# A change to a kernel

A Trainium2 kernel in Tile for eight cores. Each change is traced through the code before it is run; then its result is given, and at the end why.

## The inputs

From the reference program:

~~~python
D_MODEL = 1024
BATCH = 1
SEQ = 512
DEPTH = 4
CHUNK = 64
N_META = 16
N_MIXERS = 3
N_POOL_LAYERS = (DEPTH + 2) // 3
N_DIFF_LAYERS = (DEPTH + 1) // 3
N_CONV_LAYERS = DEPTH // 3
POOL_WINDOWS = (2, 4, 8, 16)
POOL_GROUP = D_MODEL // len(POOL_WINDOWS)
DA_HEADS = 8
DA_HEAD_DIM = D_MODEL // (2 * DA_HEADS)
Q_BLOCK = 128
REL_BUCKETS = 32
REL_MAX_DIST = 128
CONV_WIDTH = 31
FFN_HIDDEN = ((8 * D_MODEL + 3 * 256 - 1) // (3 * 256)) * 256
RMS_EPS = 1e-6
LN_EPS = 1e-5
SUBLN_EPS = 1e-5
kernel_name = 'hybrid_pool_diffattn_conformer_trunk'
_drawn_inputs = setup_float32
def setup_float32(seed: int = 0) -> dict:
    key = jax.random.key(0)
    ks = jax.random.split(key, 32)
    D, F = D_MODEL, FFN_HIDDEN
    return {
        'x': _normal(ks[0], (BATCH, SEQ, D), 1.0),
        'meta_tokens': _normal(ks[1], (N_META, D), 1.0),
        'norm_mix_g': 1.0 + _normal(ks[2], (DEPTH, D), 0.05),
        'norm_ffn_g': 1.0 + _normal(ks[3], (DEPTH, D), 0.05),
        'final_norm_g': 1.0 + _normal(ks[4], (D,), 0.05),
        'rel_bias_table': _normal(ks[5], (REL_BUCKETS, DA_HEADS), 0.5),
        'pool_w': _normal(ks[6], (N_POOL_LAYERS, len(POOL_WINDOWS), POOL_GROUP, POOL_GROUP), POOL_GROUP ** -0.5),
        'pool_b': _normal(ks[7], (N_POOL_LAYERS, D), 0.02),
        'pool_scale': 0.5 + _normal(ks[8], (N_POOL_LAYERS, D), 0.05),
        'attn_w_qkv': _normal(ks[9], (N_DIFF_LAYERS, D, 3 * D), D ** -0.5),
        'attn_w_o': _normal(ks[10], (N_DIFF_LAYERS, D, D), D ** -0.5),
        'attn_lambda_q1': _normal(ks[11], (N_DIFF_LAYERS, DA_HEAD_DIM), 0.1),
        'attn_lambda_k1': _normal(ks[12], (N_DIFF_LAYERS, DA_HEAD_DIM), 0.1),
        'attn_lambda_q2': _normal(ks[13], (N_DIFF_LAYERS, DA_HEAD_DIM), 0.1),
        'attn_lambda_k2': _normal(ks[14], (N_DIFF_LAYERS, DA_HEAD_DIM), 0.1),
        'attn_subln_g': 1.0 + _normal(ks[15], (N_DIFF_LAYERS, 2 * DA_HEAD_DIM), 0.05),
        'conv_w_in': _normal(ks[16], (N_CONV_LAYERS, D, 2 * D), D ** -0.5),
        'conv_b_in': _normal(ks[17], (N_CONV_LAYERS, 2 * D), 0.02),
        'conv_dw_w': _normal(ks[18], (N_CONV_LAYERS, CONV_WIDTH, D), CONV_WIDTH ** -0.5),
        'conv_dw_b': _normal(ks[19], (N_CONV_LAYERS, D), 0.02),
        'conv_ln_g': 1.0 + _normal(ks[20], (N_CONV_LAYERS, D), 0.05),
        'conv_ln_b': _normal(ks[21], (N_CONV_LAYERS, D), 0.02),
        'conv_w_out': _normal(ks[22], (N_CONV_LAYERS, D, D), D ** -0.5),
        'conv_b_out': _normal(ks[23], (N_CONV_LAYERS, D), 0.02),
        'ffn_w_gate': _normal(ks[24], (DEPTH, D, F), D ** -0.5),
        'ffn_w_up': _normal(ks[25], (DEPTH, D, F), D ** -0.5),
        'ffn_w_down': _normal(ks[26], (DEPTH, F, D), F ** -0.5),
    }
def setup_float32(seed=0):
    import zlib
    import numpy as np
    out = dict(_drawn_inputs(seed))
    spreads = {}
    factors = {'conv_b_in': 6.062, 'conv_dw_b': 3.624, 'conv_ln_b': 6.416, 'conv_b_out': 4.35}
    for name, (base, spread) in spreads.items():
        noise = np.random.default_rng([zlib.crc32(name.encode()), seed]).standard_normal(out[name].shape)
        drawn = base * np.exp(spread * noise) if base else spread * noise
        out[name] = __import__('jax').numpy.asarray(drawn.astype(out[name].dtype))
    for name, factor in factors.items():
        out[name] = (out[name] * factor).astype(out[name].dtype)
    return out
def setup_inputs():
    return {k: jnp.asarray(v).astype(jnp.bfloat16) for k, v in setup_float32(0).items()}
~~~

## The kernel

This version passes the check below.

~~~python
import math
import numpy as np
import ml_dtypes
import concourse.bass as bass
from concourse import mybir
AF = mybir.ActivationFunctionType
OP = mybir.AluOpType
AX = mybir.AxisListType
BF = mybir.dt.bfloat16
F32 = mybir.dt.float32
I32 = mybir.dt.int32
GROUPS = [list(range(8))]
EIGHT = ("core_a", "core_b", "hbm")
D = 1024
HID = 352
HP = 384
WINS = (2, 4, 8, 16)
LAM_INIT = 0.8 - 0.6 * math.exp(-0.3)
HALO = 15
LEAD = 3.0
STREAMS = (("A", 18, 0), ("B", 16, 144), ("C", 16, 272), ("D", 16, 400))
KT = [(0, 16), (16, 128), (144, 128), (272, 128), (400, 128)]
A0, A1, A2 = 1.8766170975431378, -1.2521378448162193, 0.3755209388266804
B1, B0 = A1 / A2, A0 / A2
MAGIC = float(0x5F3759DF)
def input_shard_spec():
    return {
        "ffn_w_gate": (None, None, EIGHT),
        "ffn_w_up": (None, None, EIGHT),
        "ffn_w_down": (None, EIGHT, None),
        "rel_bias_table": (None, EIGHT),
        "conv_dw_w": (None, None, EIGHT),
        "conv_dw_b": (None, EIGHT),
        "attn_w_o": (None, EIGHT, None),
    }
def _bucket(rel):
    n = abs(rel)
    off = 16 if rel > 0 else 0
    if n < 8:
        return off + n
    edges = (8, 12, 16, 23, 32, 46, 64, 91)
    return off + 7 + sum(n >= e for e in edges)
def _pool_matrices():
    g1 = np.zeros((8, 80, 5 * 34), np.float32)
    g2 = np.zeros((62, 2, 5, 16), np.float32)
    p3 = np.zeros((8, 33, 4, 18), np.float32)
    for s in range(8):
        a = np.zeros((80, 5, 18), np.float32)
        b = np.zeros((80, 5, 16), np.float32)
        start = max(18 * s - 31, 0)
        for t in range(18):
            g = 18 * s + t
            def row(tok):
                return tok if tok < 16 else 16 + tok - 16 - start
            for w, win in enumerate(WINS):
                cnt = min(g + 1, win)
                for tok in range(g - cnt + 1, g + 1):
                    a[row(tok), w, t] += 1.0 / cnt
                    p3[s, tok - 18 * s + HALO, w, t] += 1.0 / cnt
                a[row(g), w, t] -= 1.0
                p3[s, t + HALO, w, t] -= 1.0
            a[row(g), 4, t] = 1.0
        for t in range(16):
            for w, win in enumerate(WINS):
                for k in range(win):
                    b[49 + t + HALO - k, w, t] += 1.0 / win
                b[49 + t + HALO, w, t] -= 1.0
            b[49 + t + HALO, 4, t] = 1.0
        g1[s, :, :90] = a.reshape(80, 90)
        g1[s, :, 90:] = b.reshape(80, 80)
    for i in range(2):
        for t in range(16):
            r = 31 * i + t + HALO
            for w, win in enumerate(WINS):
                for k in range(win):
                    g2[r - k, i, w, t] += 1.0 / win
                g2[r, i, w, t] -= 1.0
            g2[r, i, 4, t] = 1.0
    return g1.reshape(640, 170), g2.reshape(62, 160), p3.reshape(264, 72)
C_ID, C_J, C_ONE, C_MROW, C_NEG, C_EPS = 0, 128, 256, 384, 512, 576
C_S18, C_S16, C_G2, C_ONE2, C_W = 832, 976, 1104, 1264, 1392
def _consts():
    b16 = ml_dtypes.bfloat16
    g1, g2, p3 = _pool_matrices()
    c = np.zeros((128, C_W), np.float32)
    c[:, C_ID:C_ID + 128] = np.eye(128)
    c[:, C_J:C_J + 128] = np.eye(128)[::-1]
    c[:, C_ONE:C_ONE + 128] = 1.0 / D
    c[0, C_MROW:C_MROW + 64] = 1.0
    c[0, C_NEG:C_NEG + 64] = -1e30
    for i, eps in enumerate((1e-6, 1e-5)):
        hi = np.float32(np.float32(eps).astype(b16))
        c[0, C_EPS + 128 * i:C_EPS + 128 * i + 128] = hi
        c[1, C_EPS + 128 * i:C_EPS + 128 * i + 128] = np.float32(eps) - hi
    for d in range(8):
        c[d, C_S18 + d * 18:C_S18 + (d + 1) * 18] = 1.0
        c[d, C_S16 + d * 16:C_S16 + (d + 1) * 16] = 1.0
    c[0:62, C_G2:C_G2 + 160] = g2
    c[0:2, C_ONE2:C_ONE2 + 128] = 1.0
    oh = np.zeros((32, 656), np.float32)
    for i in range(655):
        oh[_bucket(i - 527), i] = 1.0
    return c.astype(b16), oh.astype(b16), g1.astype(b16), p3.astype(b16)
class Stream:
    pass
def kernel(tc, ins, outs):
    from contextlib import ExitStack
    with ExitStack() as es:
        _body(es, tc, tc.nc, ins, outs[0])
def _body(es, tc, nc, ins, out):
    V, S, P, T = nc.vector, nc.scalar, nc.gpsimd, nc.tensor
    const = es.enter_context(tc.sbuf_pool(name="const", bufs=1))
    wpool = es.enter_context(tc.sbuf_pool(name="weights", bufs=1))
    work = es.enter_context(tc.sbuf_pool(name="work", bufs=1))
    psum = es.enter_context(tc.psum_pool(name="psum", bufs=1))
    def mmtile(name, dtype=F32):
        return psum.tile([128, 512 if dtype == F32 else 1024], dtype, name=name, tag="mm", bufs=8)
    pid = nc.sync.partition_id()
    c_np, oh_np, g1_np, p3_np = _consts()
    c_d = nc.inline_tensor(c_np, name="cc_c")
    oh_d = nc.inline_tensor(oh_np, name="oh_c")
    g1_d = nc.inline_tensor(g1_np, name="g1_c")
    p3_d = nc.inline_tensor(p3_np, name="p3_c")
    wgu = [wpool.tile([128, 8, 2, HP], BF, name=f"wgu{l}", tag=f"wgu{l % 3}") for l in range(3)]
    wd = [wpool.tile([128, 3, D], BF, name=f"wd{l}", tag=f"wd{l % 3}") for l in range(3)]
    wqkv = wpool.tile([128, 8, 384], BF, name="wqkv")
    wo = wpool.tile([128, D], BF, name="wo")
    wcin = wpool.tile([128, 8, 256], BF, name="wcin")
    pw = [wpool.tile([128, 8, 256], BF, name=f"pw{l}") for l in range(2)]
    cst = const.tile([128, C_W], BF, name="cst")
    warm = const.tile([128, 1], F32, name="warm")
    V.memset(warm[:], 0.0)
    x2 = ins["x"][0]
    early = wpool.tile([128, 8, D], BF, name="early", tag="wcout")
    X1, X2 = early[0:80, 0, :], early[0:62, 1, :]
    nc.scalar.dma_start(out=X1[0:16, :], in_=ins["meta_tokens"][:, :])
    S.activation(warm[:], warm[:], AF.Exp)
    xs_a = nc.s_assert_within(pid * 18 - ((pid + 7) >> 3) * 18 - ((pid + 6) >> 3) * 13, 0, 95)
    G1 = const.tile([80, 170], BF, name="G1")
    vecE = const.tile([128, 128], BF, name="vecE")
    vecL = const.tile([128, 128], BF, name="vecL")
    V.memset(vecE[:], 0.0)
    V.memset(vecL[:], 0.0)
    bo8 = const.tile([8, 3, 128], BF, name="bo8")
    rows8 = "l (r p) -> (l r) p"
    nc.sync.dma_start(out=X1[16:49, :], in_=x2[bass.ds(xs_a, 33), :])
    nc.sync.dma_start(out=X1[49:80, :], in_=x2[bass.ds(pid * 16 + 113, 31), :])
    nc.scalar.dma_start(out=cst[:], in_=c_d[:, :])
    nc.sync.dma_start(out=G1[:], in_=g1_d[bass.ds(pid * 80, 80), :])
    for r0, x0 in ((0, 241), (31, 369)):
        nc.sync.dma_start(out=X2[r0:r0 + 31, :], in_=x2[bass.ds(pid * 16 + x0, 31), :])
    nc.sync.dma_start(out=vecE[0:32, :], in_=ins["norm_mix_g"][:, :].rearrange(rows8, p=128))
    nc.sync.dma_start(out=vecE[32:64, :], in_=ins["norm_ffn_g"][:, :].rearrange(rows8, p=128))
    nc.sync.dma_start(out=vecE[64:72, :], in_=ins["final_norm_g"][:].rearrange("(r p) -> r p", p=128))
    nc.sync.dma_start(out=vecE[72:88, :], in_=ins["pool_scale"][:, :].rearrange(rows8, p=128))
    nc.sync.dma_start(out=pw[0][:], in_=ins["pool_w"][0].rearrange("g (k p) d -> p (g k) d", p=128))
    nc.sync.dma_start(out=bo8[:, 0:2, :], in_=ins["pool_b"][:, :].rearrange("l (r p) -> r l p", p=128))
    def ffn_loads(l):
        g = lambda: ins["ffn_w_gate"][l].rearrange("(c p) n -> p c n", p=128)
        u = lambda: ins["ffn_w_up"][l].rearrange("(c p) n -> p c n", p=128)
        d = ins["ffn_w_down"][l]
        yield wgu[l][:, :, 0, 0:HID], g()
        yield wgu[l][:, :, 1, 0:HID], u()
        yield wd[l][:, 0:2, :], d[0:256, :].rearrange("(c p) n -> p c n", p=128)
        yield wd[l][0:96, 2, :], d[256:352, :]
    for l in range(3):
        P.memset(wgu[l][:, :, :, HID:HP], 0.0)
        P.memset(wd[l][96:128, 2, :], 0.0)
    for o, i in ffn_loads(0):
        nc.sync.dma_start(out=o, in_=i)
    for i in range(3):
        nc.sync.dma_start(
            out=wqkv[:, :, 128 * i:128 * i + 128],
            in_=ins["attn_w_qkv"][0][:, bass.ds(pid * 128 + 1024 * i, 128)].rearrange("(c p) n -> p c n", p=128))
    oh = const.tile([32, 656], BF, name="oh")
    nc.sync.dma_start(out=oh[:], in_=oh_d[:, :])
    tab = const.tile([32, 1], BF, name="tab")
    nc.sync.dma_start(out=tab[:], in_=ins["rel_bias_table"][:, :])
    lamv = const.tile([128, 4, 64], BF, name="lamv")
    P3A = const.tile([33, 72], BF, name="P3A")
    def later_loads():
        yield [(lamv[:, i, :], ins["attn_lambda_" + nm][:, :].partition_broadcast(128))
               for i, nm in enumerate(("q1", "k1", "q2", "k2"))]
        yield [(wo[:], ins["attn_w_o"][0]), (vecL[48:49, :], ins["attn_subln_g"][:, :]),
               (vecL[0:8, :], ins["conv_ln_g"][:, :].rearrange(rows8, p=128)),
               (vecL[8:16, :], ins["conv_ln_b"][:, :].rearrange(rows8, p=128)),
               (vecL[16:47, :], ins["conv_dw_w"][0]),
               (vecL[47:48, :], ins["conv_dw_b"][:, :])]
        yield [(bo8[:, 2, :], ins["conv_b_out"][0].rearrange("(r p) -> r p", p=128)),
               (vecL[49:50, :], ins["conv_b_in"][:, bass.ds(pid * 128, 128)]),
               (vecL[50:51, :], ins["conv_b_in"][:, bass.ds(pid * 128 + 1024, 128)])]
        late["vec"] = True
        for x in ffn_loads(1):
            yield [x]
        for i in range(2):
            yield [(wcin[:, :, 128 * i:128 * i + 128],
                    ins["conv_w_in"][0][:, bass.ds(pid * 128 + 1024 * i, 128)].rearrange("(c p) n -> p c n", p=128))]
        wcout = wpool.tile([128, 8, D], BF, name="wcout", tag="wcout")
        late["wcout"] = wcout
        for c in range(0, 8, 2):
            yield [(wcout[:, c:c + 2, :], ins["conv_w_out"][0][128 * c:128 * c + 256, :].rearrange("(c p) n -> p c n", p=128))]
        for x in ffn_loads(2):
            yield [x]
        wgu.append(wpool.tile([128, 8, 2, HP], BF, name="wgu3", tag="wgu0"))
        wd.append(wpool.tile([128, 3, D], BF, name="wd3", tag="wd0"))
        V.memset(wgu[3][:, :, :, HID:HP], 0.0)
        V.memset(wd[3][96:128, 2, :], 0.0)
        yield [(pw[1][:], ins["pool_w"][1].rearrange("g (k p) d -> p (g k) d", p=128)), (P3A[:], p3_d[bass.ds(pid * 33, 33), :])]
        for x in ffn_loads(3):
            yield [x]
    late = {}
    loads = later_loads()
    def pump(ap):
        for k, (o, i) in enumerate(next(loads, [])):
            if k == 0:
                first = o
                while len(first.shape) > 2:
                    first = first[:, 0]
                V.tensor_copy(out=first[0:1, 0:1], in_=ap)
            nc.sync.dma_start(out=o, in_=i)
    ident = cst[:, C_ID:C_ID + 128]
    J = cst[:, C_J:C_J + 128]
    ones = cst[:, C_ONE:C_ONE + 128]
    def rsq(v, shape, tag):
        p, n = shape
        t = [work.tile([128, n], F32, name=f"r{i}_" + tag, tag=f"r{i}_" + tag, bufs=1)[:p, :] for i in range(3)]
        y0, a, b = t
        V.tensor_scalar(out=y0.bitcast(I32), in0=v.bitcast(I32), scalar1=-0.5, scalar2=MAGIC, op0=OP.mult, op1=OP.add)
        V.tensor_tensor(out=a, in0=v, in1=y0, op=OP.mult)
        V.tensor_tensor(out=b, in0=a, in1=y0, op=OP.mult)
        V.scalar_tensor_tensor(out=a, in0=b, scalar=B1, in1=b, op0=OP.add, op1=OP.mult)
        V.scalar_tensor_tensor(out=b, in0=a, scalar=B0, in1=y0, op0=OP.add, op1=OP.mult)
        return b
    gT = const.tile([128, 88], F32, name="gT")
    gL = const.tile([128, 51], F32, name="gL")
    extra = const.tile([128, 8], F32, name="extra")
    lam_neg = const.tile([128, 1], F32, name="lam_neg")
    diag = const.tile([128, 31, 128], BF, name="diag")
    H = const.tile([128, 528], BF, name="H")
    def setup_early():
        tp = mmtile("tpv", BF)
        T.transpose(tp[:, 0:128], vecE[:], ident)
        V.tensor_scalar(out=gT[:, 0:72], in0=tp[:, 0:72], scalar1=A2, scalar2=None, op0=OP.mult)
        V.tensor_copy(out=gT[:, 72:88], in_=tp[:, 72:88])
    def setup_bias():
        gv = const.tile([1, 656], BF, name="gv")
        for a, b in ((0, 512), (512, 656)):
            ps = mmtile("gvps")
            T.matmul(ps[0:1, 0:b - a], tab[:], oh[:, a:b], start=True, stop=True)
            V.tensor_copy(out=gv[:, a:b], in_=ps[0:1, 0:b - a])
        gd = nc.dram_tensor("bias_line", [656], BF)
        nc.sync.dma_start(out=gd[:].unsqueeze(0), in_=gv[:])
        nc.sync.dma_start(out=H[:], in_=bass.AP(gd, 0, [[1, 128], [1, 528]]))
    def setup_late():
        tp = mmtile("tpv", BF)
        T.transpose(tp[:, 0:128], vecL[:], ident)
        V.tensor_copy(out=gL[:], in_=tp[:, 0:51])
        V.tensor_scalar(out=gL[:, 0:8], in0=gL[:, 0:8], scalar1=A2, scalar2=None, op0=OP.mult)
        V.tensor_scalar(out=gL[:, 16:47], in0=gL[:, 16:47], scalar1=0.5, scalar2=None, op0=OP.mult)
        V.tensor_scalar(out=extra[:, 0:1], in0=gL[:, 48:49], scalar1=(1.0 - LAM_INIT) * A2, scalar2=None, op0=OP.mult)
        V.tensor_scalar(out=extra[:, 1:2], in0=gL[:, 50:51], scalar1=0.5, scalar2=None, op0=OP.mult)
        pr = const.tile([128, 2, 64], F32, name="lam_pr")
        sm = const.tile([128, 2], F32, name="lam_sm")
        lv = lamv[:].rearrange("p (a b) d -> p a b d", b=2)
        V.tensor_tensor(out=pr[:], in0=lv[:, :, 0, :], in1=lv[:, :, 1, :], op=OP.mult)
        V.tensor_reduce(out=sm[:], in_=pr[:], axis=AX.X, op=OP.add)
        S.activation(sm[:], sm[:], AF.Exp)
        V.tensor_tensor(out=lam_neg[:], in0=sm[:, 1:2], in1=sm[:, 0:1], op=OP.subtract)
        V.tensor_scalar(out=lam_neg[:], in0=lam_neg[:], scalar1=-LAM_INIT, scalar2=None, op0=OP.add)
    diag_done = [-1]
    def setup_diag(k):
        for j in range(diag_done[0], min(31, diag_done[0] + k)):
            V.tensor_scalar(out=diag[:, j, :], in0=ident, scalar1=gL[:, 16 + j:17 + j], scalar2=None, op0=OP.mult)
            diag_done[0] = j + 1
    streams = []
    for i, (nm, n, t0) in enumerate(STREAMS):
        st = Stream()
        st.i, st.nm, st.n, st.N, st.t0 = i, nm, n, 8 * n, t0
        st.h = const.tile([128, 8 * n], F32, name="h" + nm)
        st.prev = streams[-1] if streams else None
        st.marks = set()
        st.sel = cst[0:8, C_S18:C_S18 + 144] if n == 18 else cst[0:8, C_S16:C_S16 + 128]
        streams.append(st)
    kT = const.tile([128, 528], BF, name="kT")
    Vt = const.tile([128, 5, 128], BF, name="Vt")
    uT = const.tile([128, 30 + 528], BF, name="uT")
    flip = [0]
    def evac(dst, src, scale=None):
        flip[0] ^= 1
        if flip[0]:
            if scale is None:
                S.copy(dst, src)
            else:
                S.mul(dst, src, scale)
        elif scale is None:
            V.tensor_copy(out=dst, in_=src)
        else:
            V.tensor_scalar(out=dst, in0=src, scalar1=scale, scalar2=None, op0=OP.mult)
    def exchange(st, dst, src, gather):
        with tc.collective(replica_groups=GROUPS, shared_outs=[dst], sems=1, stream=st.nm) as cc:
            (recv,) = cc.sems
            if gather:
                inc = cc.remote_dma_broadcast_einops(dst, src, remote_sem=recv,
                                                      repeat="R p f -> S p R f" if gather is True else gather)
            else:
                inc = cc.remote_dma_broadcast_einops(dst, src, remote_sem=recv, rearrange="R p S f -> S p R f")
            cc.wait_inc(recv, inc, acquire=[dst])
    def bcast(cols, n):
        return cols.unsqueeze(2).to_broadcast([128, 8, n])
    def norm(st, gcol, out_ap=None):
        n, N, nm = st.n, st.N, st.nm
        sq = work.tile([128, N], BF, name="sq" + nm, tag="sq" + nm)
        S.activation(sq[:], st.h[:], AF.Square)
        hg = work.tile([128, 8, n], F32, name="hg" + nm, tag="hg" + nm)
        V.tensor_tensor(out=hg[:], in0=st.h[:].rearrange("p (d t) -> p d t", t=n), in1=bcast(gT[:, gcol:gcol + 8], n),
                        op=OP.mult)
        yield 0.0, 0.6
        ss = mmtile("ss")
        T.matmul(ss[:, :n], cst[0:2, C_EPS:C_EPS + 128], cst[0:2, C_ONE2:C_ONE2 + n], start=True, stop=False)
        for d in range(8):
            T.matmul(ss[:, :n], ones, sq[:, d * n:(d + 1) * n], start=False, stop=(d == 7))
        rs = rsq(ss[:, :n], (128, n), nm)
        if out_ap is None:
            xt = work.tile([128, 8, n], BF, name="xs" + nm, tag="xs" + nm)
            out_ap = xt[:]
        V.tensor_tensor(out=out_ap, in0=hg[:], in1=rs.unsqueeze(1).to_broadcast([128, 8, n]), op=OP.mult)
        st.xs = out_ap
        if "ffn0" in st.marks:
            pump(out_ap[0:1, 0, 0:1])
    def norm_gather(st, gcol):
        yield from norm(st, gcol)
        xa = work.tile([128, 8, st.N], BF, name="xa" + st.nm, tag="xa" + st.nm)
        exchange(st, xa[:], st.xs.rearrange("p d t -> p (d t)"), True)
        st.xa = xa[:].rearrange("p r (d t) -> p r d t", t=st.n)
        yield 0.3, 3.6
    def add_h(st, acc):
        V.tensor_tensor(out=st.h[:], in0=st.h[:], in1=acc[:, :st.N], op=OP.add)
    def reduce_into_h(st):
        acc = mmtile("acc")
        for r in range(8):
            T.matmul(acc[:, :st.N], ident, st.rv[:, r, :], start=(r == 0), stop=(r == 7))
        add_h(st, acc)
    def scatter_partials(st, lhs_list, rhs_list, scale):
        n, N, nm = st.n, st.N, st.nm
        snd = work.tile([128, 8, N], BF, name="snd" + nm, tag="snd" + nm)
        sv = snd[:].rearrange("p s (d t) -> p d s t", t=n)
        per = 512 // N
        K = len(rhs_list)
        for d0 in range(0, 8, per):
            nd = min(per, 8 - d0)
            p_ = mmtile("dn")
            for d in range(nd):
                for m in range(K):
                    T.matmul(p_[:, d * N:(d + 1) * N], lhs_list(m, d0 + d), rhs_list[m], start=(m == 0), stop=(m == K - 1))
            evac(sv[:, d0:d0 + nd, :, :], p_[:, :nd * N].rearrange("p (d s t) -> p d s t", d=nd, t=n), scale)
        rcv = work.tile([128, 8, N], BF, name="rcv" + nm, tag="rcv" + nm)
        exchange(st, rcv[:], snd[:], False)
        st.rv = rcv
    def ffn(st, l):
        n, N, nm, xa = st.n, st.N, st.nm, st.xa
        g_, u_ = mmtile("g"), mmtile("u")
        for half, p_ in enumerate((g_, u_)):
            for m in range(3):
                for d in range(8):
                    T.matmul(p_[:, m * N:(m + 1) * N], wgu[l][:, d, half, m * 128:(m + 1) * 128], xa[:, :, d, :],
                             start=(d == 0), stop=(d == 7))
        hid = work.tile([128, 3 * N], BF, name="hid" + nm, tag="hid" + nm)
        th = work.tile([128, 3 * N], F32, name="th" + nm, tag="th" + nm)
        if l < 2:
            S.activation(th[:], g_[:, :3 * N], AF.Tanh, scale=0.5)
            V.scalar_tensor_tensor(out=th[:], in0=th[:], scalar=1.0, in1=g_[:, :3 * N], op0=OP.add, op1=OP.mult)
        else:
            S.activation(th[:], g_[:, :3 * N], AF.Silu)
        V.tensor_tensor(out=hid[:], in0=th[:], in1=u_[:, :3 * N], op=OP.mult)
        pump(hid[0:1, 0:1])
        yield 3.3, 1.6
        scatter_partials(st, lambda m, d: wd[l][:, m, d * 128:(d + 1) * 128],
                         [hid[:, m * N:(m + 1) * N] for m in range(3)], 0.5 if l < 2 else None)
        yield 1.7, 2.8
        reduce_into_h(st)
        yield 0.6, 0.4
    def pool0_norm(g, X, K, PM, W):
        junk = early[0:80, 3 + g, :]
        ssq = work.tile([80, 1], F32, name=f"ssq0{g}")
        S.activation(junk[:K], X, AF.Square, scale=1.0 / 32.0, accum_out=ssq[:K])
        V.tensor_scalar(out=ssq[:K], in0=ssq[:K], scalar1=1e-6, scalar2=None, op0=OP.add)
        rs = rsq(ssq[:K], (K, 1), f"p{g}")
        pm = work.tile([80, 170], BF, name=f"pm{g}")
        V.tensor_scalar(out=pm[:K, :W], in0=PM, scalar1=rs, scalar2=None, op0=OP.mult)
        return pm[:K, :W]
    def pool0(st):
        n, N, nm = st.n, st.N, st.nm
        g, c0 = st.i // 2, (0, 90, 0, 80)[st.i]
        X, PM = (X1, G1) if g == 0 else (X2, cst[0:62, C_G2:C_G2 + 160])
        PS = pms[g]
        pp, acc = mmtile("pp"), mmtile("acc")
        for d in range(8):
            T.matmul(acc[:, d * n:(d + 1) * n], X[:, d * 128:(d + 1) * 128], PM[:, c0 + 4 * n:c0 + 5 * n], start=True, stop=True)
        V.tensor_copy(out=st.h[:], in_=acc[:, :N])
        for d in range(8):
            w = c0 + (d // 2) * n
            T.matmul(pp[:, d * n:(d + 1) * n], X[:, d * 128:(d + 1) * 128], PS[:, w:w + n], start=True, stop=True)
        pl = work.tile([128, 8, n], BF, name="pl" + nm)
        V.tensor_tensor(out=pl[:], in0=pp[:, :N].rearrange("p (d t) -> p d t", t=n), in1=bcast(gT[:, 0:8], n), op=OP.mult)
        yield 0.5, 0.5
        mix = mmtile("mix")
        T.matmul(mix[:, :N], bo8[:, 0, :], st.sel, start=True, stop=False)
        for d in range(8):
            g = d // 2
            for k in range(2):
                T.matmul(mix[:, d * n:(d + 1) * n], pw[0][:, 2 * g + k, (d % 2) * 128:(d % 2) * 128 + 128],
                         pl[:, 2 * g + k, :], start=False, stop=(d == 7 and k == 1))
        add_scaled(st, mix, 72)
        yield 0.5, 0.8
    def add_scaled(st, mix, col):
        t = work.tile([128, 8, st.n], F32, name="ms" + st.nm, tag="hg" + st.nm)
        V.tensor_tensor(out=t[:], in0=mix[:, :st.N].rearrange("p (d t) -> p d t", t=st.n), in1=bcast(gT[:, col:col + 8], st.n),
                        op=OP.mult)
        V.tensor_tensor(out=st.h[:], in0=st.h[:], in1=t[:].rearrange("p d t -> p (d t)"), op=OP.add)
    def qkv(st):
        n, N, t0, nm, xa = st.n, st.N, st.t0, st.nm, st.xa
        st.qT = work.tile([128, N], BF, name="qT" + nm)
        p_ = mmtile("qkv")
        for i in range(3):
            for d in range(8):
                T.matmul(p_[:, i * N:(i + 1) * N], wqkv[:, d, 128 * i:128 * i + 128], xa[:, :, d, :],
                         start=(d == 0), stop=(d == 7))
        vT = work.tile([128, N], BF, name="vT" + nm)
        S.copy(vT[:], p_[:, 2 * N:3 * N])
        V.tensor_copy(out=kT[:, t0:t0 + N], in_=p_[:, N:2 * N])
        S.mul(st.qT[:], p_[:, :N], 0.125)
        st.vT = vT
        st.marks.add("qkv")
        yield 1.7, 0.6
    def attend(st):
        n, N, t0, nm = st.n, st.N, st.t0, st.nm
        tiles = KT[:2] if st.i == 0 else [KT[st.i + 1]]
        nt = len(tiles)
        ssq = work.tile([128, nt], F32, name="ssq" + nm)
        state = []
        for ti, (q0, qn) in enumerate(tiles):
            nk = q0 + qn
            segs = [(0, nk)] if nk <= 512 else [(0, 272), (272, nk)]
            sc = []
            for c in range(2):
                pss = []
                for si, (s0, s1) in enumerate(segs):
                    L = s1 - s0
                    ps = mmtile("sc")[:, 0:L]
                    T.matmul(ps[:qn], st.qT[64 * c:64 * c + 64, q0 - t0:q0 - t0 + qn],
                             kT[64 * c:64 * c + 64, s0:s1], start=True, stop=False)
                    m0 = max(s0, nk - 64)
                    masked = qn == 128 and s1 > m0
                    T.matmul(ps[:qn], J[:, :qn], H[:, 400 - q0 + s0:400 - q0 + s1], start=False, stop=not masked)
                    if masked:
                        T.matmul(ps[:qn, m0 - s0:L], cst[0:1, C_MROW:C_MROW + qn], cst[0:1, C_NEG:C_NEG + s1 - m0],
                                 start=False, stop=True)
                    pss.append(ps)
                sc.append(pss)
            Pc, rc = [], []
            for c in range(2):
                nm_ = work.tile([128, 3], F32, name="negm", tag="negm", bufs=8)
                for si in range(len(segs)):
                    V.tensor_reduce(out=nm_[:qn, si:si + 1], in_=sc[c][si][:qn], axis=AX.X, op=OP.max, negate=True)
                nmax = nm_[:qn, 0:1]
                if len(segs) == 2:
                    V.tensor_tensor(out=nm_[:qn, 2:3], in0=nm_[:qn, 0:1], in1=nm_[:qn, 1:2], op=OP.min)
                    nmax = nm_[:qn, 2:3]
                pr = work.tile([128, 528], BF, name="prob", tag="prob", bufs=8)
                sm = work.tile([128, 4], F32, name="sums", tag="sums", bufs=8)
                for si, (s0, s1) in enumerate(segs):
                    S.activation(pr[:qn, s0:s1], sc[c][si][:qn], AF.Exp, bias=nmax, accum_out=sm[:qn, si:si + 1])
                Pc.append(pr)
                rc.append(sm)
            for c in range(2):
                sm = rc[c]
                tot = sm[:qn, 0:1]
                if len(segs) == 2:
                    V.tensor_tensor(out=sm[:qn, 2:3], in0=sm[:qn, 0:1], in1=sm[:qn, 1:2], op=OP.add)
                    tot = sm[:qn, 2:3]
                rr = sm[:qn, 3:4]
                V.reciprocal(out=rr, in_=tot)
                dg = work.tile([128, 128], BF, name="dg", tag="dg", bufs=8)
                if c == 0:
                    V.tensor_scalar(out=dg[:qn, :qn], in0=ident[:qn, :qn], scalar1=rr, scalar2=None, op0=OP.mult)
                else:
                    V.tensor_scalar(out=dg[:qn, :qn], in0=ident[:qn, :qn], scalar1=rr, scalar2=lam_neg[:qn],
                                    op0=OP.mult, op1=OP.mult)
                rc[c] = dg
            state.append((q0, qn, nk, Pc, rc))
        for ki, (k0, kn) in enumerate(KT):
            if t0 <= k0 < t0 + N:
                tp = mmtile("tpk", BF)
                T.transpose(tp[:kn, 0:128], st.vT[:, k0 - t0:k0 - t0 + kn], ident)
                V.tensor_copy(out=Vt[:kn, ki, :], in_=tp[:kn, 0:128])
        yield 0.6 + 0.25 * st.i, 2.2
        wTs = []
        for ti, (q0, qn, nk, Pc, rc) in enumerate(state):
            kts = [(ki, k0, kn) for ki, (k0, kn) in enumerate(KT) if k0 < nk]
            wT = work.tile([128, 5, 128], BF, name="wT", tag="wT", bufs=4)
            big = mmtile("wtb") if len(kts) > 1 else None
            tgt = mmtile("wt0")
            for ki, k0, kn in kts:
                dst = tgt[:kn, 0:qn] if ki == 0 else big[:kn, (ki - 1) * 128:(ki - 1) * 128 + qn]
                for c in range(2):
                    T.matmul(dst, Pc[c][:qn, k0:k0 + kn], rc[c][:qn, :qn], start=(c == 0), stop=(c == 1))
                if ki == 0:
                    V.tensor_copy(out=wT[:kn, 0, :qn], in_=dst)
            if big is not None:
                nb = len(kts) - 1
                evac(wT[:, 1:1 + nb, :].rearrange("p a b -> p (a b)"), big[:, :nb * 128])
            wTs.append((wT, kts))
        yield 0.3 + 0.15 * st.i, 0.7
        opss = []
        for ti, (q0, qn, nk, Pc, rc) in enumerate(state):
            wT, kts = wTs[ti]
            ops = mmtile("ops")
            for i, (ki, k0, kn) in enumerate(kts):
                T.matmul(ops[:qn, :128], wT[:kn, ki, :qn], Vt[:kn, ki, :], start=(i == 0), stop=(i == len(kts) - 1))
            jk = work.tile([128, 128], BF, name="jk", tag="jk", bufs=2)
            S.activation(jk[:qn], ops[:qn, :128], AF.Square, scale=128.0 ** -0.5, accum_out=ssq[:qn, ti:ti + 1])
            ob = work.tile([128, 128], F32, name="ob", tag="ob", bufs=5)
            V.tensor_copy(out=ob[:qn], in_=ops[:qn, :128])
            opss.append(ob)
        ons = []
        for ti, (q0, qn, nk, Pc, rc) in enumerate(state):
            v1 = ssq[:qn, ti:ti + 1]
            V.tensor_scalar(out=v1, in0=v1, scalar1=1e-5, scalar2=None, op0=OP.add)
            rs = rsq(v1, (qn, 1), f"o{nm}{ti}")
            on = work.tile([128, 128], BF, name="on", tag="on", bufs=5)
            V.tensor_scalar(out=on[:qn], in0=opss[ti][:qn], scalar1=rs, scalar2=None, op0=OP.mult)
            ons.append(on)
        yield 0.3, 2.4
        oT = work.tile([128, N], BF, name="oT" + nm)
        tp = mmtile("tpo", BF)
        for ti, (q0, qn, nk, Pc, rc) in enumerate(state):
            T.transpose(tp[:, q0 - t0:q0 - t0 + qn], ons[ti][:qn, :], ident[:qn, :qn])
        S.mul(oT[:], tp[:, :N], extra[:, 0:1])
        yield 0.1, 0.4
        scatter_partials(st, lambda m, d: wo[:, d * 128:(d + 1) * 128], [oT[:]], None)
        yield 0.6, 3.3
        reduce_into_h(st)
        yield 0.6, 0.4
    def conv(st):
        n, N, t0, nm, xa = st.n, st.N, st.t0, st.nm, st.xa
        if t0 == 0:
            V.memset(uT[:, 0:30], 0.0)
        p_ = mmtile("cag")
        for i in (1, 0):
            for d in range(8):
                T.matmul(p_[:, i * N:(i + 1) * N], wcin[:, d, 128 * i:128 * i + 128], xa[:, :, d, :],
                         start=(d == 0), stop=(d == 7))
        th = work.tile([128, N], F32, name="cth" + nm, tag="f0" + nm)
        ab = work.tile([128, N], F32, name="cab" + nm, tag="f1" + nm)
        S.activation(th[:], p_[:, N:2 * N], AF.Tanh, bias=extra[:, 1:2], scale=0.5)
        S.activation(ab[:], p_[:, 0:N], AF.Identity, bias=gL[:, 49:50])
        V.scalar_tensor_tensor(out=uT[:, 30 + t0:30 + t0 + N], in0=th[:], scalar=1.0, in1=ab[:], op0=OP.add, op1=OP.mult)
        st.marks.add("conv")
        yield 1.1, 1.2
        dw = mmtile("dw")
        for j in range(31):
            T.matmul(dw[:, :N], diag[:, j, :], uT[:, t0 + j:t0 + j + N], start=(j == 0), stop=(j == 30))
        snd = work.tile([128, 8, n], BF, name="csnd" + nm)
        S.activation(snd[:].rearrange("p s t -> p (s t)"), dw[:, :N], AF.Identity, bias=gL[:, 47:48])
        rcv = work.tile([128, 8, n], BF, name="crcv" + nm)
        exchange(st, rcv[:], snd[:], False)
        yield 2.1, 2.3
        mu = mmtile("mu")
        for r in range(8):
            T.matmul(mu[:, :n], ones, rcv[:, r, :], start=(r == 0), stop=(r == 7))
        xc = work.tile([128, 8, n], F32, name="xc" + nm, tag="f0" + nm)
        V.tensor_tensor(out=xc[:], in0=rcv[:], in1=mu[:, :n].unsqueeze(1).to_broadcast([128, 8, n]), op=OP.subtract)
        sq = work.tile([128, 8, n], BF, name="csq" + nm, tag="sq" + nm)
        S.activation(sq[:], xc[:], AF.Square)
        V.tensor_tensor(out=xc[:], in0=xc[:], in1=bcast(gL[:, 0:8], n), op=OP.mult)
        yield 0.3, 0.9
        vr = mmtile("vr")
        T.matmul(vr[:, :n], cst[0:2, C_EPS + 128:C_EPS + 256], cst[0:2, C_ONE2:C_ONE2 + n], start=True, stop=False)
        for r in range(8):
            T.matmul(vr[:, :n], ones, sq[:, r, :], start=False, stop=(r == 7))
        rs = rsq(vr[:, :n], (128, n), nm)
        V.tensor_tensor(out=xc[:], in0=xc[:], in1=rs.unsqueeze(1).to_broadcast([128, 8, n]), op=OP.mult)
        V.tensor_tensor(out=xc[:], in0=xc[:], in1=bcast(gL[:, 8:16], n), op=OP.add)
        z = work.tile([128, 8, n], BF, name="lz" + nm)
        S.activation(z[:], xc[:], AF.Silu)
        yield 0.3, 2.6
        acc = mmtile("acc")
        T.matmul(acc[:, :N], bo8[:, 2, :], st.sel, start=True, stop=False)
        for d in range(8):
            for r in range(8):
                T.matmul(acc[:, d * n:(d + 1) * n], late["wcout"][:, r, d * 128:(d + 1) * 128], z[:, r, :],
                         start=False, stop=(d == 7 and r == 7))
        add_h(st, acc)
        yield 1.7, 0.4
    def pool3(st):
        n, N, nm = st.n, st.N, st.nm
        yh = work.tile([128, 8, HALO + n], BF, name="yh" + nm)
        yield from norm(st, 24, yh[:, :, HALO:])
        hs = work.tile([128, 8, HALO], BF, name="hs" + nm)
        V.tensor_copy(out=hs[:], in_=yh[:, :, n:n + HALO])
        hr = work.tile([128, 9, 8 * HALO], BF, name="hr" + nm)
        st.hr = hr
        exchange(st, hr[:, 1:9, :], hs[:].rearrange("p d t -> p (d t)"), True)
        if st.prev is None:
            V.memset(hr[:, 0, :], 0.0)
        st.marks.add("halo")
        yield 0.3, 4.6
        if st.prev is not None:
            V.tensor_copy(out=hr[:, 0, :], in_=st.prev.hr[:, 8, :])
        K = HALO + n
        PM = P3A if st.i == 0 else cst[0:31, C_G2:C_G2 + 80]
        dpid = nc.vector.partition_id()
        V.tensor_copy(out=yh[:, :, 0:HALO].unsqueeze(1),
                      in_=hr[:, bass.ds(dpid, 1), :].rearrange("p o (d t) -> p o d t", t=HALO))
        yield 0.0, 0.6
        z = work.tile([128, D], BF, name="z3" + nm, tag="snd" + nm)
        for b in range(2):
            zp = mmtile("zp")
            for g in range(2):
                for k in range(2):
                    c = 2 * (2 * b + g) + k
                    T.matmul(zp[:K, 256 * g:256 * g + 256], yh[:, c, :], pw[1][:, c, :], start=(k == 0), stop=(k == 1))
            evac(z[:K, 512 * b:512 * b + 512], zp[:K, :512])
        yield 1.1, 0.7
        mix = mmtile("mix")
        T.matmul(mix[:, :N], bo8[:, 1, :], st.sel, start=True, stop=False)
        for d in range(8):
            w = d // 2
            T.matmul(mix[:, d * n:(d + 1) * n], z[:K, d * 128:(d + 1) * 128], PM[:K, w * n:(w + 1) * n],
                     start=False, stop=(d == 7))
        add_scaled(st, mix, 80)
        yield 0.3, 0.8
    def finish(st):
        n, N, nm = st.n, st.N, st.nm
        yield from norm(st, 64)
        yield 0.3, 2.0
        tp = mmtile("tpf", BF)
        for d in range(8):
            T.transpose(tp[:n, d * 128:(d + 1) * 128], st.xs[:, d, :], ident)
        fs = work.tile([n, D], BF, name="fs" + nm, tag="snd" + nm)
        S.copy(fs[:, 0:512], tp[:n, 0:512])
        V.tensor_copy(out=fs[:, 512:1024], in_=tp[:n, 512:1024])
        o2 = out[0]
        if st.i == 0:
            fr = wpool.tile([n, 8, D], BF, name="fr" + nm, tag="wcout")
            exchange(st, fr[:], fs[:], True)
            nc.sync.dma_start(out=o2[0:2, :], in_=fr[16:18, 0, :])
            nc.sync.dma_start(out=o2[2:128, :].rearrange("(r t) d -> t r d", t=n), in_=fr[:, 1:8, :])
        else:
            fr = work.tile([N, D], BF, name="fr" + nm, tag="rcv" + nm)
            exchange(st, fr[:], fs[:], "R p f -> S (R p) f")
            nc.sync.dma_start(out=o2[st.t0 - 16:st.t0 - 16 + N, :], in_=fr[:])
        yield 0.6, 1.0
    def program(st):
        yield from pool0(st)
        yield from norm_gather(st, 32)
        for l in range(4):
            yield from ffn(st, l)
            st.marks.add(f"ffn{l}")
            if l == 0:
                yield from norm_gather(st, 8)
                yield from qkv(st)
                yield "qkv"
                yield from attend(st)
            elif l == 1:
                yield from norm_gather(st, 16)
                yield "conv"
                yield from conv(st)
            elif l == 2:
                yield "halo"
                yield from pool3(st)
            if l < 3:
                yield from norm_gather(st, 32 + 8 * (l + 1))
        yield from finish(st)
    setup_early()
    pms = [pool0_norm(0, X1, 80, G1[:], 170), pool0_norm(1, X2, 62, cst[0:62, C_G2:C_G2 + 160], 160)]
    progs = {st.i: program(st) for st in streams}
    ready = {st.i: 0.1 * st.i for st in streams}
    done = {st.i: 0.0 for st in streams}
    gate = {}
    now = 0.0
    nstep = 0
    while progs:
        ok = [i for i in progs if i not in gate or i == 0 or gate[i] in streams[i - 1].marks]
        base = min(done[k] for k in progs)
        i = min(ok, key=lambda k: (max(ready[k], now), done[k] - base > LEAD, k))
        try:
            with nc.named_scope(f'S{nstep}_{streams[i].nm}'):
                r = next(progs[i], None)
            if r is None:
                raise StopIteration
            g_ = progs[i].gi_yieldfrom
            print('STEP',nstep,streams[i].nm,round(now,2),round(ready[i],2),str(r).replace(' ',''),g_.__name__ if g_ else '-', g_.gi_frame.f_lineno if g_ else 0)
        except StopIteration:
            del progs[i]
            continue
        if isinstance(r, str):
            gate[i] = r
            continue
        gate.pop(i, None)
        now = max(now, ready[i]) + r[0]
        done[i] += r[0]
        ready[i] = now + r[1]
        nstep += 1
        if nstep == 12:
            setup_bias()
        if "vec" in late and diag_done[0] == -1:
            diag_done[0] = 0
            setup_late()
        elif 0 <= diag_done[0] < 31:
            setup_diag(2)
~~~

## The check

Each version is built for the chip and then run in the instruction-level simulator with its race detector on. The run must end, and the outputs must be finite and agree with the reference within bounds. A version can fail by a data race, a semaphore race, a deadlock, NaN or inf, wrong values, a read of memory that it has not written, or a refusal by the build. The simulator fills memory that was never written with NaN and refuses most reads of bytes that still belong to an earlier tile. Tile gives a tile its slot at its first write; tiles of one tag take their slots in the order in which the code first writes them, while other ready work may be reordered; a deadlock over slots is found when the kernel is built.

## Change 1, to the kernel above

~~~diff
--- before.py
+++ after.py
@@ -159,26 +159,27 @@
         g = lambda: ins["ffn_w_gate"][l].rearrange("(c p) n -> p c n", p=128)
         u = lambda: ins["ffn_w_up"][l].rearrange("(c p) n -> p c n", p=128)
         d = ins["ffn_w_down"][l]
-        yield wgu[l][:, :, 0, 0:HID], g()
-        yield wgu[l][:, :, 1, 0:HID], u()
-        yield wd[l][:, 0:2, :], d[0:256, :].rearrange("(c p) n -> p c n", p=128)
+        for c in range(0, 8, 4):
+            yield wgu[l][:, c:c + 4, 0, 0:HID], g()[:, c:c + 4, :]
+            yield wgu[l][:, c:c + 4, 1, 0:HID], u()[:, c:c + 4, :]
+        yield wd[l][:, 0, :], d[0:128, :]
+        yield wd[l][:, 1, :], d[128:256, :]
         yield wd[l][0:96, 2, :], d[256:352, :]
     for l in range(3):
         P.memset(wgu[l][:, :, :, HID:HP], 0.0)
         P.memset(wd[l][96:128, 2, :], 0.0)
     for o, i in ffn_loads(0):
         nc.sync.dma_start(out=o, in_=i)
-    for i in range(3):
-        nc.sync.dma_start(
-            out=wqkv[:, :, 128 * i:128 * i + 128],
-            in_=ins["attn_w_qkv"][0][:, bass.ds(pid * 128 + 1024 * i, 128)].rearrange("(c p) n -> p c n", p=128))
     oh = const.tile([32, 656], BF, name="oh")
-    nc.sync.dma_start(out=oh[:], in_=oh_d[:, :])
     tab = const.tile([32, 1], BF, name="tab")
-    nc.sync.dma_start(out=tab[:], in_=ins["rel_bias_table"][:, :])
     lamv = const.tile([128, 4, 64], BF, name="lamv")
     P3A = const.tile([33, 72], BF, name="P3A")
     def later_loads():
+        for i in range(3):
+            yield [(wqkv[:, :, 128 * i:128 * i + 128],
+                    ins["attn_w_qkv"][0][:, bass.ds(pid * 128 + 1024 * i, 128)].rearrange("(c p) n -> p c n", p=128))]
+        yield [(oh[:], oh_d[:, :]), (tab[:], ins["rel_bias_table"][:, :])]
+        late["qkv"] = late["bias"] = True
         yield [(lamv[:, i, :], ins["attn_lambda_" + nm][:, :].partition_broadcast(128))
                for i, nm in enumerate(("q1", "k1", "q2", "k2"))]
         yield [(wo[:], ins["attn_w_o"][0]), (vecL[48:49, :], ins["attn_subln_g"][:, :]),
@@ -192,32 +193,44 @@
         late["vec"] = True
         for x in ffn_loads(1):
             yield [x]
+        late["ffn1"] = True
         for i in range(2):
             yield [(wcin[:, :, 128 * i:128 * i + 128],
                     ins["conv_w_in"][0][:, bass.ds(pid * 128 + 1024 * i, 128)].rearrange("(c p) n -> p c n", p=128))]
         wcout = wpool.tile([128, 8, D], BF, name="wcout", tag="wcout")
+        late["wcin"] = True
+        for c in range(8):
+            yield [(wcout[:, c, :], ins["conv_w_out"][0][128 * c:128 * c + 128, :])]
         late["wcout"] = wcout
-        for c in range(0, 8, 2):
-            yield [(wcout[:, c:c + 2, :], ins["conv_w_out"][0][128 * c:128 * c + 256, :].rearrange("(c p) n -> p c n", p=128))]
         for x in ffn_loads(2):
             yield [x]
+        late["ffn2"] = True
         wgu.append(wpool.tile([128, 8, 2, HP], BF, name="wgu3", tag="wgu0"))
         wd.append(wpool.tile([128, 3, D], BF, name="wd3", tag="wd0"))
         V.memset(wgu[3][:, :, :, HID:HP], 0.0)
         V.memset(wd[3][96:128, 2, :], 0.0)
         yield [(pw[1][:], ins["pool_w"][1].rearrange("g (k p) d -> p (g k) d", p=128)), (P3A[:], p3_d[bass.ds(pid * 33, 33), :])]
+        late["pool"] = True
         for x in ffn_loads(3):
             yield [x]
+        late["ffn3"] = True
     late = {}
+    npump = [0]
     loads = later_loads()
-    def pump(ap):
-        for k, (o, i) in enumerate(next(loads, [])):
-            if k == 0:
-                first = o
-                while len(first.shape) > 2:
-                    first = first[:, 0]
-                V.tensor_copy(out=first[0:1, 0:1], in_=ap)
-            nc.sync.dma_start(out=o, in_=i)
+    def pump(ap, groups=2):
+        npump[0] += 1
+        for _ in range(groups):
+            for o, i in next(loads, []):
+                if ap is not None:
+                    first = o
+                    while len(first.shape) > 2:
+                        first = first[:, 0]
+                    V.tensor_copy(out=first[0:1, 0:1], in_=ap)
+                    ap = None
+                nc.sync.dma_start(out=o, in_=i)
+    def ensure(label):
+        while label not in late:
+            pump(None, 1)
     ident = cst[:, C_ID:C_ID + 128]
     J = cst[:, C_J:C_J + 128]
     ones = cst[:, C_ONE:C_ONE + 128]
@@ -325,7 +338,7 @@
             out_ap = xt[:]
         V.tensor_tensor(out=out_ap, in0=hg[:], in1=rs.unsqueeze(1).to_broadcast([128, 8, n]), op=OP.mult)
         st.xs = out_ap
-        if "ffn0" in st.marks:
+        if npump[0] or st.i == 3:
             pump(out_ap[0:1, 0, 0:1])
     def norm_gather(st, gcol):
         yield from norm(st, gcol)
@@ -357,6 +370,8 @@
         exchange(st, rcv[:], snd[:], False)
         st.rv = rcv
     def ffn(st, l):
+        if l:
+            ensure(f"ffn{l}")
         n, N, nm, xa = st.n, st.N, st.nm, st.xa
         g_, u_ = mmtile("g"), mmtile("u")
         for half, p_ in enumerate((g_, u_)):
@@ -419,6 +434,7 @@
         V.tensor_tensor(out=st.h[:], in0=st.h[:], in1=t[:].rearrange("p d t -> p (d t)"), op=OP.add)
     def qkv(st):
         n, N, t0, nm, xa = st.n, st.N, st.t0, st.nm, st.xa
+        ensure("qkv")
         st.qT = work.tile([128, N], BF, name="qT" + nm)
         p_ = mmtile("qkv")
         for i in range(3):
@@ -543,6 +559,7 @@
         yield 0.6, 0.4
     def conv(st):
         n, N, t0, nm, xa = st.n, st.N, st.t0, st.nm, st.xa
+        ensure("wcin")
         if t0 == 0:
             V.memset(uT[:, 0:30], 0.0)
         p_ = mmtile("cag")
@@ -557,6 +574,7 @@
         V.scalar_tensor_tensor(out=uT[:, 30 + t0:30 + t0 + N], in0=th[:], scalar=1.0, in1=ab[:], op0=OP.add, op1=OP.mult)
         st.marks.add("conv")
         yield 1.1, 1.2
+        setup_diag(31)
         dw = mmtile("dw")
         for j in range(31):
             T.matmul(dw[:, :N], diag[:, j, :], uT[:, t0 + j:t0 + j + N], start=(j == 0), stop=(j == 30))
@@ -584,6 +602,7 @@
         z = work.tile([128, 8, n], BF, name="lz" + nm)
         S.activation(z[:], xc[:], AF.Silu)
         yield 0.3, 2.6
+        ensure("wcout")
         acc = mmtile("acc")
         T.matmul(acc[:, :N], bo8[:, 2, :], st.sel, start=True, stop=False)
         for d in range(8):
@@ -613,6 +632,7 @@
         V.tensor_copy(out=yh[:, :, 0:HALO].unsqueeze(1),
                       in_=hr[:, bass.ds(dpid, 1), :].rearrange("p o (d t) -> p o d t", t=HALO))
         yield 0.0, 0.6
+        ensure("pool")
         z = work.tile([128, D], BF, name="z3" + nm, tag="snd" + nm)
         for b in range(2):
             zp = mmtile("zp")
@@ -662,6 +682,7 @@
                 yield from qkv(st)
                 yield "qkv"
                 yield from attend(st)
+                st.marks.add("attn")
             elif l == 1:
                 yield from norm_gather(st, 16)
                 yield "conv"
@@ -702,10 +723,10 @@
         done[i] += r[0]
         ready[i] = now + r[1]
         nstep += 1
-        if nstep == 12:
+        if late.pop("bias", False):
             setup_bias()
         if "vec" in late and diag_done[0] == -1:
             diag_done[0] = 0
             setup_late()
-        elif 0 <= diag_done[0] < 31:
+        elif 0 <= diag_done[0] < 31 and "attn" in streams[1].marks:
             setup_diag(2)
~~~

### Trace

1. The hunks in order.
 - `ffn_loads`: gate and up loads split into halves `c:c + 4`, `wd` rows split per 128. Seven groups per layer instead of four.
 - `wqkv`, `oh`, `tab` loads move from the prologue into `later_loads`, as groups 1-4. Flags `qkv`, `bias` added.
 - Flags `ffn1`, `wcin`, `ffn2`, `pool`, `ffn3` added. `wcout` is loaded in eight groups and `late["wcout"]` is set after them.
 - `pump` takes two groups and gates only the first DMA; `ensure` is new.
 - `norm` pumps under `npump[0] or st.i == 3`.
 - `ensure` calls in `ffn`, `qkv`, `conv` (twice), `pool3`; `setup_diag(31)` in `conv`; mark `attn`.
 - `setup_bias` is triggered by `bias`; background `setup_diag(2)` waits for stream B's `attn`.
 No tile, tag, semaphore or PSUM shape is added.

2. Shapes. `g()[:, c:c + 4, :]` is [128, 4, 352], as is `wgu[l][:, c:c + 4, 0, 0:HID]`. `d[0:128, :]` and `d[128:256, :]` match `wd[l][:, 0, :]` and `[:, 1, :]`; with `d[256:352, :]` all 352 rows are covered. The pieces c=0 and c=4 cover all eight chunks. `wcout[:, c, :]` takes 128 rows for c=0..7, covering 1024. In `pump`, `first` reduces a 3-D destination to 2-D, [128, 352] for the gate and up pieces, and takes one element at partition 0; 2-D ones such as `oh[:]` and `wo[:]` pass directly. All are SBUF bf16 copies on the vector engine. Legal.

3. Group numbers: 1-3 `wqkv`, 4 `oh`/`tab`, 5 `lamv`, 6 `wo` with `vecL` rows, 7 `bo8` with `vecL` rows, 8-14 layer 1, 15-16 `wcin`, 17-24 `wcout`, 25-31 layer 2, 32 `pw[1]`/`P3A`, 33-39 layer 3. A flag is set when the generator resumes for the following group, so after the loads it names are already written. `ensure("ffn1")`, for example, ends having issued group 15.

4. Can `ensure` spin? The last flag, `ffn3`, is set on resuming after group 39; that `next(loads, [])` returns `[]` and the loop ends. `bias` is popped but never ensured. The others are never removed. Closed.

5. The scheduler uses only the yielded pairs, `ready`, `done` and marks used as gates; none of these changes, and `attn` gates nothing in it. By hand: A, B run pool0's first step (now 1.0), A, B the second (2.0), C first (2.5), A norm, D first (3.0), B norm, C second (3.5), A gather (3.8), B gather (4.1), D second (4.6), C norm and gather (5.5), D norm and gather (6.4). A, B and C do not pump there, as `npump[0]` is 0. D does: groups 1, 2.

6. Continuing: A's `ffn(st, 0)` first step at 7.4 pumps 3, 4 (now 10.7). B's pumps 5, 6 (14.0); resuming for 5 sets `qkv` and `bias`, so `setup_bias` follows this step. Now A has done 4.6 against base 1.3, over `LEAD`, so C goes: groups 7, 8, and `vec` is set (17.3); `setup_late` follows. D goes at 17.3: groups 9, 10 (20.6). Then the scatter steps of A, B and C, A's reduce, D's scatter; none pumps.

7. Does `attend` read `H`, `lam_neg`, `extra` or `wo` before they are written? No `ensure` names `vec`. By step 6, `setup_bias` and `setup_late` are written at B's and C's ffn0 steps, and `wo` is in group 6. A's `attend` comes after its second norm and `qkv`, much later. `setup_bias` reads `tab` and `oh`, issued in group 4. `setup_late` transposes `vecL`, whose last rows 49 and 50 are in group 7. Closed by the `late["vec"] = True` placement after that yield.

8. The trigger code is skipped when `r` is a string through `continue`. Could a flag be missed? It stays in `late` until a tuple step; and by step 6 both flags are consumed after ffn0 steps, which yield `3.3, 1.6`.

9. Shared slot `wcout`: `early` holds `X1` and `X2`, read by `pool0`. The `wcout` tile is first written at group 17. Every stream's X reads are in pool0's first step, all written before group 1. So no later reader of `early` exists. The release waits only on earlier instructions.

10. Shared slots `wgu0` and `wd0`: `wgu3` and `wd3` get their memsets on resuming for group 32. All `wgu[0]` reads are in the four steps of step 6, and all `wd[0]` reads in the scatter steps, with only 10 groups issued. Could faster pumping overtake a layer-0 read? At group 10 all are written, so no.

11. Ungated DMAs: `ap = None` after one copy, and `ensure` gates nothing. Could a DMA of layer 3 land on `wgu[0]` bytes still being read? In `wgu3` it touches columns disjoint from the memset. The tile is allocated in a reused slot, and several disjoint writers from different engines into one reused slot already occur in printed lines: `snd` with `bufs=1` is filled by `evac` alternating `S.copy` and `V.tensor_copy` after an earlier exchange read it. Tile's release depends on all accessors of the old tile and the new tile's writers are ordered behind it. The single-element copy is a pacing dependency, not a protection. The gated case also holds: copy, then overlapping DMA, write-after-write tracked, so no stray value remains.

12. Deadlock by queue order? In the order written, the sync DMAs are groups 3, 4 (the first DMA of the pair waiting on A's `hid`), 5, 6 (the first on B's `hid`), then the `bias_line` write and `H` read, then 7, 8. `bias_line` waits on `gv`, which waits on matmuls that need only groups up to 4. `setup_late` needs group 7, whose first DMA waits on C's `hid`, written earlier. Every wait points backwards. PSUM: `g`, `u`, `gvps`, `tpv` and the `attend` tiles each have their readers written within the same step or setup, so the moved setups hold none of the eight `mm` slots across later code.

13. `bias_line` is written and then read through a raw access pattern of `gd`. Those lines are untouched; both DMAs remain on the sync queue in the same order. The Trainium skill's DMA page says queue order alone does not make written bytes visible, so the wait must come from Tile tracking the DRAM tensor `gd`, which both operands name. The move alters no operand of either.

14. `conv`: `setup_diag(31)` could misbehave with `diag_done[0] == -1`, starting at j=-1. Step 6 has set it to 0 by C's ffn0, before any `conv`. From any value k in 0..31 the range runs to 31 and later calls are empty. Each `diag[:, j, :]` is thus written before the `dw` matmuls, as the call precedes them. `ensure("wcin")` precedes the `wcin` matmuls, and `late["wcout"]` is indexed only after `ensure("wcout")`.

15. `ffn`: `wgu[l]` and `wd[l]` are indexed after `ensure`; for l=3 this also guarantees the two appends. Layer 0 loads stay in the prologue. `pool3` picks `P3A` as an object early, but reads it and `pw[1]` after `ensure("pool")`.

16. `finish` of A puts `fr` in tag `wcout`. Faster loads only move the `wcout` writes earlier, and the order of conv steps against A's finish is that of the unchanged scheduler. No new hazard enters through the diff. SBUF does not grow.

17. Weighing: no fault found. The riskiest new access is `lam_neg`/`extra` in `attend`, with no `ensure`; the hand run shows `late["vec"]` is set at C's first ffn step. The next riskiest is the ungated `wgu3` load, closed by slot release in step 11. The forecast is that the version passes.

Verdict before the run: it passes the check (chance of passing: 88 in 100).

### Result

The version passed the check.

## Why change 1 passed

A near version read memory that it had not written, or went out of bounds:

~~~text
concourse.bass_interp.WorkerFailure: Worker process crashed during simulation: 1 (exit code 1), 2 (exit code 1), 3 (exit code 1), 4 (exit code 1), 5 (exit code 1), 6 (exit code 1), 7 (exit code 1), 8 (exit code 1)
Worker 1 raised RuntimeError: Attempt to read data for sbuf tensor wd1_112 (id: 10) accessed memory that's partially uninitialized
(The other workers' errors are in this exception's `raised`, and on stderr.)
~~~

From that version to this one (the hunks that bear on the fault; 7 others are left out):

~~~diff
--- before.py
+++ after.py
@@ -194,13 +194,16 @@
         for x in ffn_loads(1):
             yield [x]
+        late["ffn1"] = True
         for i in range(2):
             yield [(wcin[:, :, 128 * i:128 * i + 128],
                     ins["conv_w_in"][0][:, bass.ds(pid * 128 + 1024 * i, 128)].rearrange("(c p) n -> p c n", p=128))]
         wcout = wpool.tile([128, 8, D], BF, name="wcout", tag="wcout")
-        late["wcout"] = wcout
+        late["wcin"] = True
         for c in range(8):
             yield [(wcout[:, c, :], ins["conv_w_out"][0][128 * c:128 * c + 128, :])]
+        late["wcout"] = wcout
         for x in ffn_loads(2):
             yield [x]
+        late["ffn2"] = True
         wgu.append(wpool.tile([128, 8, 2, HP], BF, name="wgu3", tag="wgu0"))
         wd.append(wpool.tile([128, 3, D], BF, name="wd3", tag="wd0"))
@@ -208,18 +211,25 @@
         V.memset(wd[3][96:128, 2, :], 0.0)
         yield [(pw[1][:], ins["pool_w"][1].rearrange("g (k p) d -> p (g k) d", p=128)), (P3A[:], p3_d[bass.ds(pid * 33, 33), :])]
+        late["pool"] = True
         for x in ffn_loads(3):
             yield [x]
+        late["ffn3"] = True
     late = {}
     npump = [0]
     loads = later_loads()
-    def pump(ap):
+    def pump(ap, groups=2):
         npump[0] += 1
-        for k, (o, i) in enumerate(next(loads, [])):
-            if k == 0:
-                first = o
-                while len(first.shape) > 2:
-                    first = first[:, 0]
-                V.tensor_copy(out=first[0:1, 0:1], in_=ap)
-            nc.sync.dma_start(out=o, in_=i)
+        for _ in range(groups):
+            for o, i in next(loads, []):
+                if ap is not None:
+                    first = o
+                    while len(first.shape) > 2:
+                        first = first[:, 0]
+                    V.tensor_copy(out=first[0:1, 0:1], in_=ap)
+                    ap = None
+                nc.sync.dma_start(out=o, in_=i)
+    def ensure(label):
+        while label not in late:
+            pump(None, 1)
     ident = cst[:, C_ID:C_ID + 128]
     J = cst[:, C_J:C_J + 128]
@@ -361,4 +371,6 @@
         st.rv = rcv
     def ffn(st, l):
+        if l:
+            ensure(f"ffn{l}")
         n, N, nm, xa = st.n, st.N, st.nm, st.xa
         g_, u_ = mmtile("g"), mmtile("u")
~~~

The weakest place is a weight read written into the program before its load. In `later_loads`, layer 1 is groups 8 to 14, and `wd[1]` is 12 to 14. A matmul written before those DMAs has no writer to wait for; this rule follows from the code and the message.

The near version issued one group per `pump` and had no `ensure`. With the schedule and the `norm` condition printed here, 11 pumps come before stream A's `ffn(st, 1)`: D's first norm, the four layer-0 `ffn` steps, the next norm of each of the four streams, and the one after that of A and of B. That gives 11 groups, enough for `wgu[1]`. The first layer-1 `ffn` steps of A and B add groups 12 and 13 before A's scatter step, so group 14, `wd[l][0:96, 2, :]`, is still missing there. The message names `wd1_112` as "partially uninitialized", which fits: the memset of `wd[l][96:128, 2, :]` had filled part of it. The exact matmul is likely the first layer-1 `scatter_partials`; the message does not name it.

Here `groups=2` turns those 11 pumps into 22 groups, and `ensure(f"ffn{l}")` at the head of `ffn` removes the dependence on the count. `late["ffn1"] = True` runs only when the generator resumes after group 14, so all seven loads are written before the first read of `wgu[1]` or `wd[1]`. Tile then orders the matmuls behind them. Which of the two lines alone would suffice was not run.

The trace in hindsight. The forecast was right. Steps 3 and 15 decided it: the flag follows the loads, and `ensure` precedes the reads. The recount confirms seven groups per layer, 39 in all, the schedule to 20.6, and ten groups issued after D's layer-0 step.

Step 17 ranked `lam_neg`/`extra` first; the near run failed on layer-1 weights, a place step 15 closed in one line. Step 11 rested on Tile's slot release, partly by analogy with `snd`, and step 13 on Tile tracking `gd`. The pass settles both for this simulated run, not for a chip. No second fault was named.

To carry over. When weight loads are issued lazily from a generator, count the groups issued before each first read, or find a guard at the reader whose flag is set only after the last load it names.
